# A change to a kernel

A Trainium2 kernel in raw Bass. Each change is traced through the code before it is run; then its result is given, and at the end why.

## The inputs

From the reference program:

~~~python
D_MODEL = 1024
BATCH = 1
SEQ = 512
DEPTH = 2
DEC_BATCH = 8
DEC_SEQ = 4
PAST_LEN = 2048
PAGE_SIZE = 128
HEAD_DIM = 64
N_Q_HEADS = 12
N_KV_HEADS = 4
GQA_GROUP = N_Q_HEADS // N_KV_HEADS
WINDOW = 128
Q_BLOCK = WINDOW
ROPE_THETA = 10000.0
CONV_CH = N_Q_HEADS * HEAD_DIM
CONV_W = 3
N_MEM = 256
N_X_HEADS = 4
X_DIM = N_X_HEADS * HEAD_DIM
D_FF = 4 * D_MODEL
N_MIXERS = 2
N_ATT_LAYERS = (DEPTH + 1) // 2
N_CONV_LAYERS = DEPTH // 2
ATT_IN = N_Q_HEADS * HEAD_DIM + 2 * N_KV_HEADS * HEAD_DIM + X_DIM
CONV_IN = 3 * CONV_CH + X_DIM
MIX_OUT = CONV_CH + X_DIM
EPS = 1e-6
NEG = -1e30
kernel_name = "hybrid_swa_sink_shortconv_memxattn_step"
_drawn_inputs = setup_inputs
def setup_inputs(seed: int = 0) -> dict:
    key = jax.random.key(seed)
    ks = jax.random.split(key, 24)
    f32 = jnp.float32
    def nrm(k, shape, scale=1.0):
        return jax.random.normal(k, shape, f32) * scale
    def gain(k, shape):
        return 1.0 + 0.05 * jax.random.normal(k, shape, f32)
    return {
        "x_prompt": nrm(ks[0], (BATCH, SEQ, D_MODEL)),
        "x_sample": nrm(ks[1], (DEC_BATCH, DEC_SEQ, D_MODEL)),
        "mem_prompt": nrm(ks[2], (BATCH, N_MEM, D_MODEL)),
        "cache_swa_k": nrm(ks[3], (N_ATT_LAYERS, DEC_BATCH, WINDOW, N_KV_HEADS, HEAD_DIM)),
        "cache_swa_v": nrm(ks[4], (N_ATT_LAYERS, DEC_BATCH, WINDOW, N_KV_HEADS, HEAD_DIM)),
        "state_conv": nrm(ks[5], (N_CONV_LAYERS, DEC_BATCH, CONV_W - 1, CONV_CH)),
        "cache_mem_k": nrm(ks[6], (DEPTH, DEC_BATCH, N_MEM, N_X_HEADS, HEAD_DIM)),
        "cache_mem_v": nrm(ks[7], (DEPTH, DEC_BATCH, N_MEM, N_X_HEADS, HEAD_DIM)),
        "norm_mix": gain(ks[8], (DEPTH, D_MODEL)),
        "w_in_att": nrm(ks[9], (N_ATT_LAYERS, D_MODEL, ATT_IN), D_MODEL ** -0.5),
        "q_norm_att": gain(ks[10], (N_ATT_LAYERS, HEAD_DIM)),
        "k_norm_att": gain(ks[11], (N_ATT_LAYERS, HEAD_DIM)),
        "sinks": nrm(ks[12], (N_ATT_LAYERS, N_Q_HEADS), 0.5),
        "w_in_conv": nrm(ks[13], (N_CONV_LAYERS, D_MODEL, CONV_IN), D_MODEL ** -0.5),
        "conv_w": nrm(ks[14], (N_CONV_LAYERS, CONV_W, CONV_CH), CONV_W ** -0.5),
        "norm_mem": gain(ks[15], (DEPTH, D_MODEL)),
        "w_mem_kv": nrm(ks[16], (DEPTH, D_MODEL, 2 * X_DIM), D_MODEL ** -0.5),
        "q_norm_x": gain(ks[17], (DEPTH, HEAD_DIM)),
        "k_norm_x": gain(ks[18], (DEPTH, HEAD_DIM)),
        "w_out": nrm(ks[19], (DEPTH, MIX_OUT, D_MODEL), MIX_OUT ** -0.5),
        "norm_mlp": gain(ks[20], (DEPTH, D_MODEL)),
        "w_up": nrm(ks[21], (DEPTH, D_MODEL, D_FF), D_MODEL ** -0.5),
        "w_down": nrm(ks[22], (DEPTH, D_FF, D_MODEL), D_FF ** -0.5),
    }
def setup_inputs(seed=0):
    import zlib
    import numpy as np
    out = dict(_drawn_inputs(seed))
    spreads = {}
    factors = {'q_norm_att': 5.609, 'sinks': 8.0, 'q_norm_x': 8.0}
    for name, (base, spread) in spreads.items():
        noise = np.random.default_rng([zlib.crc32(name.encode()), seed]).standard_normal(out[name].shape)
        drawn = base * np.exp(spread * noise) if base else spread * noise
        out[name] = __import__('jax').numpy.asarray(drawn.astype(out[name].dtype))
    for name, factor in factors.items():
        out[name] = (out[name] * factor).astype(out[name].dtype)
    return out
~~~

## The kernel

This version passes the check below. Parts that the changes do not touch are left out, as marked.

~~~python
from contextlib import ExitStack
import numpy as np
import concourse.bass as bass
from concourse import mybir
D = 1024
SEQ = 512
SB, ST = 8, 4
NS = SB * ST
NT = SEQ + NS
HALF = NT // 2
KC = D // 128
NMEM = 256
HD = 64
NQH, NKV, NXH = 12, 4, 4
GRP = NQH // NKV
# ... lines 16 to 23 left out
SCALE = HD ** -0.5
DUO = 256
Q_MEM, Q_ATT, Q_OUT0 = 0, 2, 5
Q_MLP0 = 7
Q_CONV = Q_MLP0 + 4 * GROUPS
Q_OUT1 = Q_CONV + 5
Q_MLP1 = Q_OUT1 + 2
# ... lines 31 to 46 left out
def build_kernel(nc, xT, memT, wst, cst, rope, swakT, swav, xkT, xv, yT, o_kp, o_vp, o_cp, o_mk, o_mv,
# ... lines 48 to 58 left out
    X, _ = place("x_res", [128, KC, NT])
# ... lines 60 to 80 left out
    rstd, at_rstd = place("rstd", [128, NT])
    ptx, _ = place("ptx", [128, 2, 256], at=at_rstd)
    psq, at_psq = place("psq", [128, NT])
    pacc, _ = place("pacc", [128, NT])
# ... lines 85 to 115 left out
    with ExitStack() as ctx:
        def sem(name):
            return ctx.enter_context(nc.semaphore(name))
        zps = [ctx.enter_context(nc.psum_tensor(f"zps{i}", [128, 2, 512], f32)) for i in range(2)]
        tps = ctx.enter_context(nc.psum_tensor("tps", [128, 2, 512], f32))
        ops = ctx.enter_context(nc.psum_tensor("ops", [128, 2, 512], f32))
        w_in = [sem(f"w_in{d}") for d in range(2)]
        w_his = [sem(f"w_his{d}") for d in range(2)]
        w_his_half, w_los_half = sem("w_his_half"), sem("w_los_half")
        w_los = [sem(f"w_los{d}") for d in range(2)]
        z_full = [sem(f"z_full{s}") for s in range(2)]
        z_free = [sem(f"z_free{s}") for s in range(2)]
        ld = {n: sem("ld_" + n) for n in ("con", "con2", "mem0", "mem1", "x", "rope", "kt", "vb", "kx0", "kx1", "vx0", "vx1")}
        m_hi, m_full, m_los = sem("m_hi"), sem("m_full"), [sem(f"m_lo{l}") for l in range(2)]
        a_his, a_los = sem("a_his"), sem("a_los")
        sq_acc, pool_ch = sem("sq_acc"), sem("pool_chain")
        s_full, s_sd, s_rstd = sem("s_full"), sem("s_sd"), sem("s_rstd")
        n_sq, n_ms, n_sd, n_out = (sem("n_" + s) for s in ("sq", "ms", "sd", "out"))
        r_sw, r_out = [sem(f"r_sw{i}") for i in range(2)], sem("r_out")
        v_t, v_out = sem("v_t"), sem("v_out")
        ch = sem("dve_chain")
        u_sq, u_hi, u_lo = sem("u_sq"), sem("u_hi"), sem("u_lo")
        w_sum12, w_sum34, w_sum1, w_sum2 = sem("w_sum12"), sem("w_sum34"), sem("w_sum1"), sem("w_sum2")
# ... lines 139 to 144 stand in the diff
        y_mul, u_sq2 = sem("y_mul"), sem("u_sq2")
        g_s, g_max, g_exp, g_r, g_p, g_pv, g_t, g_pt, g_o, g_ohi, g_olo = (
            sem("g_" + s) for s in ("s", "max", "exp", "r", "p", "pv", "t", "pt", "o", "ohi", "olo"))
        qp_rdy, kt_new = sem("qp_rdy"), sem("kt_new")
        c_o, c_tail, c_read, c_hi, c_lo = (sem("c_" + s) for s in ("o", "tail", "read", "hi", "lo"))
        b_out, kp_out, win_out, vn_out, stored = (sem(s) for s in ("b_out", "kp_out", "win_out", "vn_out", "stored"))
        y_out, st_rdy = sem("y_out"), sem("st_rdy")
# ... lines 152 to 167 left out
        def taken(eng, q, p):
            eng.wait_ge(z_free[p % 2], q * 2 + (p // 2 + 1))
# ... lines 170 to 176 stand in the diff
        X_STEP = {1: 1, 5: 2, 6: 3, 2: 4, 3: 4, 7: 5, 4: 3}
        def w_form(part, f, n=1):
            return wf_hl[part][:, f:f + n, :, :]
# ... lines 180 to 182 left out
        def w_block(d, row, col):
            return stage[:, d].rearrange("p (a b) n -> p a b n", b=2)[:, :, col, row * 128:(row + 1) * 128]
        def bank_b(n):
            return zps[n % 2][:, 0, 0:HALF]
# ... lines 187 to 213 left out
        def norm_panel(n):
            kind, l, i = NORMS[n]
            q0 = {"mem": l, "att": Q_ATT, "qx": Q_ATT if l == 0 else Q_CONV}[kind]
            return q0 + i // 4, i % 4
# ... lines 218 to 235 left out
        def scaled(j, p):
            done = [scaled_by(i, u) for i in range(j) for u in range(2 * pairs(i))] + [scaled_by(j, u) for u in range(2 * p + 2)]
            return done.count("pool"), done.count("dve")
# ... lines 239 to 309 left out
        def _(sp):
# ... lines 311 to 314 left out
            def weights(q0, q1):
                with sp.Fori(q0, q1) as q:
# ... lines 317 to 321 left out
            weights(1, Q_OUT0 + 1)
# ... lines 323 to 336 left out
            weights(Q_OUT0 + 1, QUADS)
        @block.tensor
        def _(pe):
# ... lines 340 to 343 left out
            def panel(q, p, hi, lo, c0=0, c1=NT, ready=None, guard=True, order=range(KC), between=None):
# ... lines 345 to 347 left out
                elif p % 2 == 0 or not guard:
# ... lines 349 to 353 left out
                for j, k in enumerate(order):
# ... lines 355 to 361 left out
                    if j == KC - 1:
                        mm.then_inc(z_full[slot], 1)
# ... lines 364 to 370 stand in the diff
                for h in range(parts):
                    mm = pe.matmul(tps[:, h, 0:w], ones, pacc[:, h * w:(h + 1) * w], start=True, stop=True)
# ... lines 373 to 383 left out
            def turn_memv(n):
                l, c = n // 2, n % 2
                taken(pe, Q_MEM + l, 2 + c)
# ... lines 387 to 391 left out
            def turn_v(c):
                taken(pe, Q_ATT + 2, 2 + c)
# ... lines 394 to 398 left out
            def score_pair(j, p):
# ... lines 400 to 404 left out
                if 0 <= n < 2:
                    taken(pe, Q_OUT0 - 1, 2 + n)
# ... lines 407 to 440 left out
            def turn_pair(j, p):
# ... lines 442 to 453 left out
                bank = tps[:, n % 2]
                for i in range(2):
                    u = 2 * p + i
                    for t in range(width(j) // 128):
                        mm = pe.transpose(bank[:, t * 256 + i * 128:t * 256 + (i + 1) * 128], sm[slot(j)][:, u, t * 128:(t + 1) * 128], ident)
                    if GR[j][0] == "ss":
                        mm = pe.transpose(bank[0:NS, 256 + i * 128:256 + (i + 1) * 128], sm[slot(j)][:, u, 160:192], ident)
# ... lines 461 to 527 left out
            def out_proj(q0, l, ready, order):
                for m in range(8):
                    if m == 0:
# ... lines 531 to 538 stand in the diff
                    for j, (pw, px) in enumerate(((0, 0), (0, 1), (1, 0))):
                        mm = pe.matmul(bank, wf_hl[pw][:, fw, a, :], x_form(l, px, fx, a)[:, 0, :], start=(begin and a == 0 and j == 0),
                                       stop=(a == KC // 2 - 1 and j == 2), skip_group_check=True)
                mm.then_inc(done, 1)
            def product_1(q, l, u, n, fresh):
                pe.wait_ge(w_lo_a11, u + 1)
                if n < 2:
# ... lines 546 to 552 stand in the diff
                    pe.wait_ge(z_free[n], q * 2)
                else:
# ... lines 555 to 560 stand in the diff
                pe.wait_ge(w_los[n % 2], q + (n // 2 + 1))
                if not early or n >= 2:
                    pe.wait_ge(c11_out, u - 1)
                product(2, bank_a(n), l, True, fresh, prod[2])
            def product_7(l, u, n, fresh):
                pe.wait_ge(w_lo_s34, u + 1)
                pe.wait_ge(u2_out, u + 1)
                product(7, bank_b(n), l, False, fresh, prod[7])
            def product_3(l, u, n, fresh):
                pe.wait_ge(u5_out, u + 1)
                product(3, bank_c(n), l, False, fresh, z_full[0])
            def product_4(l, u, n, fresh):
                pe.wait_ge(c22_out, u + 1)
                product(4, bank_b(n), l, False, fresh, z_full[1])
            def mlp_group(q, l, u0, early=False, fresh=False, stat=None):
# ... lines 576 to 590 stand in the diff
                    colsum(stat, NT)
                for m in range(8):
                    if m == 0:
                        pe.wait_ge(z_free[1], q * 2 + 3)
                    panel(q + (2 + m // 4), m % 4, *act_hl[l], ready=(lambda k: (u_lo, u0 * 2 + (k + 1))) if m == 0 else None)
            def mlp(q0, l, stat):
                mlp_group(q0, l, 16 * l, early=l == 0, fresh=True, stat=stat)
                with nc.Fori(1, GROUPS, engines=[mybir.EngineType.PE], hint_back_edge=True) as g:
                    mlp_group(g * 4 + q0, l, g * 4 + 16 * l)
# ... lines 600 to 626 left out
            out_proj(Q_OUT0, 0, lambda k: (g_olo, O0_READY[k]), range(KC))
            mlp(Q_MLP0, 0, 3)
# ... lines 629 to 652 left out
            out_proj(Q_OUT1, 1, lambda j: (c_lo, j + 1), O1_ORDER)
            mlp(Q_MLP1, 1, 5)
        @block.vector
        def _(dve):
            chained = [0]
            def link(ins):
                chained[0] += 1
                ins.then_inc(ch, 1)
# ... lines 661 to 667 left out
            def lo_s12(u):
                dve.wait_ge(w_hi_s12, u + 1)
                dve.tensor_tensor(w_form(1, W_S1, 2), wsum[:, 0:2], w_form(0, W_S1, 2).bitcast(f32), ALU.subtract).then_inc(w_lo_s12, 1)
# ... lines 671 to 676 stand in the diff
                dve.wait_ge(w_hi_s34, u + 1)
# ... lines 678 to 684 stand in the diff
                dve.wait_ge(w_his[d], q + (n // 2 + 1))
                src = stage[:, d].rearrange("p (a b) (f n) -> p b f a n", b=2, f=2)[:, 1]
                dve.tensor_tensor(w_form(1, W_A12, 2), src, w_form(0, W_A12, 2).bitcast(f32), ALU.subtract).then_inc(w_los[d], 1)
            def take_scaled(q, p, out, cols=NT):
                full(dve, q, p)
                if cols > 512:
                    ins = dve.tensor_tensor(halves(out), zp(p % 2), halves(rstd[:, :]), ALU.mult)
                else:
                    ins = dve.tensor_tensor(out, zps[p % 2][:, 0, 0:cols], rstd[:, 0:cols], ALU.mult)
                ins.then_inc(z_free[p % 2], 1)
            def inv_rms(n, cols):
                dve.wait_ge(s_sd, n)
                dve.reciprocal(rstd[:, 0:cols], tmp[:, 2, 0:cols]).then_inc(s_rstd, 1)
                dve.wait_ge(s_rstd, n)
            def head_norm(n):
# ... lines 700 to 702 left out
                taken(dve, *norm_panel(n))
# ... lines 704 to 712 left out
            def norm_lo(n, k, norm):
                dve.wait_ge(a_his, 4 * n + k + 1)
                hi, lo = act_hl[NORM_TO[n]]
                dve.scalar_tensor_tensor(out=lo[:, k, :], in0=X[:, k, :], scalar=gain(norm, k),
                                         in1=hi[:, k, :].bitcast(f32), op0=ALU.mult, op1=ALU.subtract).then_inc(a_los, 1)
            def residual(q, m):
# ... lines 719 to 721 left out
                dve.tensor_tensor(halves(X[:, m, :]), zp(p % 2), halves(X[:, m, :]), ALU.add).then_inc(z_free[p % 2], 1)
            def scaled_residual(q, m):
                p = m % 4
                full(dve, q + m // 4, p)
                dve.tensor_tensor(halves(tmp[:, 0, :]), zp(p % 2), halves(rstd[:, :]), ALU.mult).then_inc(y_mul, 1)
                return p
            def max_pair(j, p):
# ... lines 729 to 731 left out
                elif p == 0:
                    dve.wait_ge(g_s, PAIR0[j + 1])
                before = j - 3 if j < G_L1 else max(j - 2, G_L1 - 1)
                if p == 0 and before >= 0:
                    dve.wait_ge(g_t, PAIR0[before + 1])
# ... lines 737 to 739 left out
                for hf in range(2):
# ... lines 741 to 743 left out
                    elif kind == "ss":
# ... lines 745 to 747 left out
                    first = 3.0e38 if n0 is None else nsink[:, n0 + u:n0 + u + 1]
                    ins = dve.tensor_tensor_reduce(out=sm[b][:, u, 0:w], in0=score_cols(j, p, hf), in1=mask, scale=-SCALE, scalar=first,
                                                   op0=ALU.add, op1=ALU.min, accum_out=st[:, b, 0, u:u + 1])
                ins.then_inc(g_max, 1)
# ... lines 752 to 762 left out
            def product_lo(n):
                dve.wait_ge(g_ohi, n + 1)
                hi, lo = act_hl[0]
                for dst, src in product_parts(n):
                    ins = dve.tensor_tensor(dst(lo, 0), src, dst(hi, 0).bitcast(f32), ALU.subtract)
                ins.then_inc(g_olo, 1)
            def attention_0():
                for j in range(1, G_L1 + 4):
                    if j == J_SX[0]:
                        split_lo(Q_OUT0, 0)
# ... lines 773 to 781 left out
            def raw_even(l, norm, a):
                x = X[:, 2 * a, :]
# ... lines 784 to 788 left out
            def raw_odd(l, norm, a):
                x0, x1, g0, g1 = X[:, 2 * a, :], X[:, 2 * a + 1, :], gain(norm, 2 * a), gain(norm, 2 * a + 1)
# ... lines 791 to 793 left out
                link(dve.scalar_tensor_tensor(out=x_tmp(a, T_D6), in0=x0[:, 0:HALF], scalar=g0, in1=x_tmp(a, T_D7),
                                              op0=ALU.mult, op1=ALU.add))
                dve.scalar_tensor_tensor(out=x_tmp(a, T_T4), in0=x1[:, 0:HALF], scalar=g1, in1=x_tmp(a, T_D6),
                                         op0=ALU.mult, op1=ALU.subtract).then_inc(x_raw, 2)
            def form_lo(l, norm, a, step):
                dve.wait_ge(x_his, 20 * l + 5 * a + step)
                by2 = (lambda t: t.rearrange("p (f t) -> p f t", f=2))
                f, n, src, by = {1: (X_B11, 1, X[:, 2 * a, 0:HALF].unsqueeze(1), gain(norm, 2 * a)),
                                 2: (X_D5, 1, x_tmp(a, T_D5).unsqueeze(1), 1.0),
                                 3: (X_D6, 2, by2(tmp[:, 3 * (a % 2) + 1, :]), -1.0),
                                 4: (X_B21, 2, by2(X[:, 2 * a + 1, :]), gain(norm, 2 * a + 1)),
# ... lines 805 to 819 stand in the diff
                    if m % 2 == 0:
                        raw_even(l, norm, a)
                        form_lo(l, norm, a, 1)
                        form_lo(l, norm, a, 2)
                    else:
# ... lines 825 to 830 stand in the diff
                dve.tensor_tensor(lo[:, m, :], tmp[:, 3 + m % 2, :], hi[:, m, :].bitcast(f32),
                                  ALU.subtract).then_inc(u_lo, 1)
            def take_c11(u, n):
                dve.wait_ge(t1_out, u + 1)
                dve.wait_ge(prod[2], u + 1)
                dve.tensor_tensor(half_tmp(0, 0), bank_a(n), t1_buf(n), ALU.add).then_inc(c11_out, 1)
            def take_c12(q, u, n):
                dve.wait_ge(u2_out, u + 1)
                dve.wait_ge(z_full[0], q * 2 + (n + 1))
                dve.tensor_tensor(half_tmp(0, 1), bank_c(n), u2_buf(n), ALU.add).then_inc(z_free[0], 1)
            def take_c22(u, n):
                dve.wait_ge(u5_out, u + 1)
                dve.wait_ge(prod[7], u + 1)
                dve.tensor_tensor(c22_buf, bank_b(n), u5_buf, ALU.add).then_inc(c22_out, 1)
                dve.wait_ge(c22_out, u + 1)
                dve.scalar_tensor_tensor(out=half_tmp(4, 1), in0=c22_buf, scalar=0.0, in1=c22_buf, op0=ALU.min,
                                         op1=ALU.mult).then_inc(h2_out, 1)
            def mean_square(n):
                dve.wait_ge(s_full, n)
                dve.tensor_scalar(halves(tmp[:, 0, :]), tps[:, :, 0:HALF], 1.0 / D, EPS, ALU.mult, ALU.add).then_inc(s_sd, 1)
                dve.wait_ge(s_sd, n)
                dve.reciprocal(rstd[:, :], tmp[:, 0, :]).then_inc(s_rstd, 1)
                dve.wait_ge(s_rstd, n)
            def mlp_group(q, l, u0, y0, stat=None, then=None, more=True):
                for n in range(4):
# ... lines 856 to 878 stand in the diff
                    mean_square(stat)
                for m in range(8):
                    if m < 6:
                        split_next(q + (2 + m // 4), m % 4)
                    elif m == 6 and more:
# ... lines 884 to 889 stand in the diff
                    dve.wait_ge(y_mul, y0 + (m + 1))
                    dve.tensor_tensor(X[:, m, :], tmp[:, 0, :], X[:, m, :], ALU.add).then_inc(z_free[p % 2], 1)
                    dve.wait_ge(z_free[p % 2], (q + (2 + m // 4)) * 2 + (p // 2 + 1))
                    if then:
                        norm_lo(then[0], m, then[1])
            def mlp(q0, l, stat, then):
                mlp_group(q0, l, 16 * l, 32 * l, stat=stat)
                with dve.Fori(1, GROUPS - 1) as g:
                    mlp_group(g * 4 + q0, l, g * 4 + 16 * l, g * 8 + 32 * l)
                g = GROUPS - 1
                mlp_group(q0 + 4 * g, l, 16 * l + 4 * g, 32 * l + 8 * g, then=then, more=False)
# ... lines 901 to 910 left out
            for half, made, done in ((0, w_his_half, w_los_half), (1, w_his[0], w_los[0])):
                dve.wait_ge(made, 1)
                c = slice(half * 128, half * 128 + 128)
                dve.tensor_tensor(w_lo[:, 0, :, c], stage[:, 0, :, c], w_hi[:, 0, :, c].bitcast(f32), ALU.subtract).then_inc(done, 1)
# ... lines 915 to 947 left out
            out_proj(Q_OUT0, 0, 2)
            mlp(Q_MLP0, 0, 3, (2, 1))
# ... lines 950 to 1006 left out
        def _(act):
            sd_free = [None]
            def copy(out, in_, **kw):
                return act.activation(out, in_, ACT.Copy, **kw)
            def split_hi(q, d, first=False):
# ... lines 1012 to 1014 left out
                copy(w_hi[:, d], stage[:, d]).then_inc(w_his[d], 1)
# ... lines 1016 to 1031 left out
            def square(n):
                taken(act, *norm_panel(n))
                if n >= 2:
                    act.wait_ge(n_ms, n - 1)
                act.activation(tmp[:, n % 2, 0:norm_cols(n)], norm_src(n), ACT.Square).then_inc(n_sq, 1)
            def norm_hi(n, k, norm):
                copy(act_hl[NORM_TO[n]][0][:, k, :], X[:, k, :], scale=gain(norm, k)).then_inc(a_his, 1)
            def exp_pair(j, p):
                b, w = slot(j), width(j) + (first_sink(j) is not None)
                act.wait_ge(g_max, PAIR0[j] + p + 1)
                for hf in range(2):
                    u = unit(j, p, hf)
                    ins = act.activation(sm[b][:, u, 0:w], sm[b][:, u, 0:w], ACT.Exp, bias=st[:, b, 0, u:u + 1],
                                         scale=-1.0, accum_out=st[:, b, 1, u:u + 1])
                if p == pairs(j) - 1:
                    ins.then_inc(g_exp, 1)
            def probs_out(j, p):
# ... lines 1049 to 1051 left out
                bank = tps[:, n % 2].rearrange("p (t c) -> p t c", t=2)
                if kind == "ss":
                    copy(pts[:, 0, c], bank[:, 0])
                    ins = copy(pts[0:NS, 1, c], bank[0:NS, 1])
                elif j == J_SX[0]:
                    ins = copy(ptx[:, :, :], bank)
                elif width(j) == 128:
                    ins = copy(pt[:, j % 2, 0, c], bank[:, 0])
                else:
                    ins = copy(pt[:, j % 2, :, c], bank)
                ins.then_inc(g_pt, 1)
            def product_out(n):
# ... lines 1064 to 1066 left out
                for dst, src in product_parts(n):
                    ins = copy(dst(act_hl[0][0], 0) if n < P_L0 else dst(ocross, 6), src)
                ins.then_inc(g_ohi, 1)
            def turned_v(c):
                act.wait_ge(v_t, 5 + c)
                copy(vp[:, :, c * 128:(c + 1) * 128], ops[:, 0, :].rearrange("p (t d) -> p t d", t=4))
                copy(vn[0:NS, c * 128:(c + 1) * 128], ops[0:NS, 1, 0:128]).then_inc(v_out, 1)
# ... lines 1074 to 1085 left out
            def form_hi(l, norm, a, step):
# ... lines 1087 to 1091 left out
                f, n, src, by = {1: (X_B11, 1, X[:, 2 * a, 0:HALF].unsqueeze(1), gain(norm, 2 * a)),
                                 2: (X_D5, 1, x_tmp(a, T_D5).unsqueeze(1), 1.0),
                                 3: (X_D6, 2, by2(tmp[:, 3 * (a % 2) + 1, :]), -1.0),
# ... lines 1095 to 1117 stand in the diff
                if n == 0:
                    act.wait_ge(z_full[1], q * 2)
                else:
                    act.wait_ge(z_full[0], q * 2 + n)
# ... lines 1122 to 1132 stand in the diff
                act.wait_ge(w_in[d], (q + n // 2) * 16 + 16)
                act.wait_ge(z_full[1], q * 2 + n)
                src = stage[:, d].rearrange("p (a b) (f n) -> p b f a n", b=2, f=2)[:, 1]
                copy(w_form(0, W_A12, 2), src).then_inc(w_his[d], 1)
            def copy_t1(u, n, early):
                if not early or n >= 2:
                    act.wait_ge(c11_out, u - 1)
                act.wait_ge(prod[1], u + 1)
                copy(t1_buf(n), bank_b(n)).then_inc(t1_out, 1)
            def copy_u5(u, n, early):
                if not early or n >= 1:
                    act.wait_ge(c22_out, u)
                act.wait_ge(prod[5], u + 1)
                copy(u5_buf, bank_c(n)).then_inc(u5_out, 1)
            def copy_u2(q, u, n):
                if n >= 2:
                    act.wait_ge(z_free[0], q * 2 + (n - 1))
                else:
                    act.wait_ge(z_free[0], q * 2)
                act.wait_ge(prod[6], u + 1)
                copy(u2_buf(n), bank_b(n)).then_inc(u2_out, 1)
            def squared_1(q, u, h, n, early):
                if not early or n >= 1:
                    act.wait_ge(u_lo, h - 1)
                act.wait_ge(z_free[0], q * 2 + (n + 1))
                act.activation(tmp[:, 3, :], tmp[:, 0, :], ACT.Relu).then_inc(u_relu, 1)
                act.wait_ge(u_relu, u + 1)
                act.activation(tmp[:, 3, :], tmp[:, 3, :], ACT.Square).then_inc(u_sq, 1)
            def hidden_1_hi(l, u, n):
                act.wait_ge(u_sq, u + 1)
                copy(act_hl[l][0][:, 2 * n, :], tmp[:, 3, :]).then_inc(u_hi, 1)
            def relu_21(q, h, n, early):
                if not early or n >= 1:
                    act.wait_ge(u_lo, h)
                act.wait_ge(z_full[1], q * 2 + (n + 1))
                act.activation(half_tmp(4, 0), bank_b(n), ACT.Relu, scale=-1.0).then_inc(z_free[1], 1)
            def square_21(q, u, n):
                act.wait_ge(z_free[1], q * 2 + (n + 1))
                act.activation(half_tmp(4, 0), half_tmp(4, 0), ACT.Square).then_inc(u_sq2, 1)
            def hidden_2_hi(q, l, u, n):
# ... lines 1173 to 1199 stand in the diff
                        hidden_2_hi(q, l, u - 1, n - 1)
                    if n < 3:
                        copy_t1(u + 1, n + 1, early)
                    if n < 2:
                        hi_a11(q, u + 2, n + 2)
                squared_1(q, u0 + 3, u0 * 2 + 6, 3, early)
                relu_21(q, u0 * 2 + 6, 3, early)
                hidden_1_hi(l, u0 + 3, 3)
                square_21(q, u0 + 3, 3)
                hidden_2_hi(q, l, u0 + 3, 3)
                for m in range(8):
                    if m < 6:
                        split_next(q + (2 + m // 4), m % 4)
# ... lines 1213 to 1218 stand in the diff
                        taken(act, q + 2 + m // 4, m % 4)
                        norm_hi(then[0], m, then[1])
                    if last:
# ... lines 1222 to 1228 stand in the diff
                mlp_group(q0 + 4 * g, l, 16 * l + 4 * g, then=then, last=last, more=False)
            def memory_hi(l, k):
                copy(act_hl[1][0][:, k, l * NMEM:(l + 1) * NMEM], memx[:, k, :], scale=gain(4 + l, k)).then_inc(m_hi, 1)
# ... lines 1232 to 1238 left out
            def memory_full(k):
                act.wait_ge(sq_acc, 1)
                copy(msq[:, k, :], memx[:, k, :], scale=gain(5, k)).then_inc(m_full, 1)
# ... lines 1242 to 1247 left out
            act.dma_start(X[:, :, :], xT).then_inc(ld["x"], 16)
# ... lines 1249 to 1252 left out
            copy(w_hi[:, 0, :, 0:128], stage[:, 0, :, 0:128]).then_inc(w_his_half, 1)
            copy(w_hi[:, 0, :, 128:DUO], stage[:, 0, :, 128:DUO]).then_inc(w_his[0], 1)
            memory_hi(1, 0)
            memory_hi(1, 1)
            split_hi(0, 1, first=True)
# ... lines 1258 to 1293 left out
            out_proj(Q_OUT0, 0, 2)
            mlp(Q_MLP0, 0, (2, 1), False)
            def mixer_hi(n):
# ... lines 1297 to 1301 left out
                copy(act_hl[1][0][:, c, :], oconv[:, c, :] if c < 6 else ocross[:, c - 6, :]).then_inc(c_hi, 1)
# ... lines 1303 to 1323 left out
            full(act, Q_OUT1 - 1, 3)
# ... lines 1325 to 1328 left out
            out_proj(Q_OUT1, 1, 3)
            mlp(Q_MLP1, 1, None, True)
            act.wait_ge(y_out, 16 * 8)
        @block.gpsimd
        def _(pool):
            n_chain = [0]
            def link(ins):
                n_chain[0] += 1
                ins.then_inc(pool_ch, 1)
                pool.wait_ge(pool_ch, n_chain[0])
            def sums_12(q, u, n):
                d = n % 2
                pool.wait_ge(w_in[d], (q + n // 2) * 16 + 16)
                if not isinstance(u, int) or u > 0:
                    pool.wait_ge(w_lo_s12, u)
                    pool.wait_ge(w_sum34, u)
                pool.tensor_tensor(wsum[:, 0], w_block(d, 1, 0), w_block(d, 1, 1), ALU.add).then_inc(w_sum1, 1)
                pool.wait_ge(w_sum1, u + 1)
                pool.tensor_tensor(wsum[:, 1], wsum[:, 0], w_block(d, 0, 0), ALU.add).then_inc(w_sum12, 1)
            def up_sums(q0, l):
                for n in range(1, 4):
                    sums_12(q0, 16 * l + n, n)
# ... lines 1351 to 1362 stand in the diff
                for k in range(KC):
                    before(k)
                    x = src[:, k, 0:cols]
                    if k == 0:
                        link(pool.tensor_tensor(pacc[:, 0:cols], x, x, ALU.mult))
                        continue
                    link(pool.tensor_tensor(psq[:, 0:cols], x, x, ALU.mult))
                    ins = pool.tensor_tensor(pacc[:, 0:cols], pacc[:, 0:cols], psq[:, 0:cols], ALU.add)
# ... lines 1371 to 1377 stand in the diff
                    ins = pool.tensor_copy(dst[r, h // 2, :, h * 4:h * 4 + 4],
                                           src(h // 2)[r, SEQ:NT].rearrange("p (b t) -> p b t", b=SB))
                ins.then_inc(qp_rdy, 1)
            def scale(j):
# ... lines 1382 to 1384 left out
                for u in range(2 * pairs(j)):
                    if scaled_by(j, u) == "dve":
                        continue
                    ins = pool.tensor_scalar(sm[at][:, u, 0:w], sm[at][:, u, 0:w], st[:, at, 2, u:u + 1], None, ALU.mult)
                    if kind != "ss":
                        ins.then_inc(g_p, 1)
                if kind == "ss":
                    link(ins)
# ... lines 1393 to 1401 left out
            for n in (4, 2):
                link(pool.tensor_tensor(msq[:, 0:n, :], msq[:, 0:n, :], msq[:, n:2 * n, :], ALU.add))
            pool.tensor_tensor(pacc[:, 0:NMEM], msq[:, 0, :], msq[:, 1, :], ALU.add).then_inc(sq_acc, 1)
# ... lines 1405 to 1409 left out
            sum_squares(2, X, NT, lambda k: None)
# ... lines 1411 to 1416 left out
            for r in range(8):
# ... lines 1418 to 1421 left out
                pool.tensor_tensor(z, z, other, ALU.add).then_inc(r_out, 1)
# ... lines 1423 to 1429 left out
            for c in range(6):
                for hf in range(2):
                    r, at = slice(64 * hf, 64 * hf + 64), (hf * GRP + c % GRP) * ST
                    ins = pool.tensor_copy(qs[r, c // GRP, :, at:at + ST],
                                           z0[r, 2 + c, SEQ:NT].rearrange("p (b t) -> p b t", b=SB))
            ins.then_inc(qp_rdy, 1)
            spread_queries(lambda hp: z0[:, 8 + hp, :], qpad0)
            pool.wait_ge(qp_rdy, 2)
            for j in range(G_L1):
# ... lines 1439 to 1443 left out
                    pool.wait_ge(g_o, PRODUCT.index(("ss", 0, 1)) + 1)
                    pool.dma_start(kxs[1][:, :, :, :], xkT[0, 1]).then_inc(ld["kx1"], 16)
# ... lines 1446 to 1452 stand in the diff
                pool.dma_start(kxs[i][:, :, :, :], xkT[1, i]).then_inc(ld[f"kx{i}"], 16)
            sum_squares(4, X, NT, lambda k: taken(pool, Q_CONV - 2 + k // 4, k % 4))
# ... lines 1455 to 1463 left out
            pool.wait_ge(c_tail, CONVC)
            pool.tensor_copy(stails[:, :, :, :], sconv[:, :, :, ST:ST + 2]).then_inc(st_rdy, 1)
# ... lines 1466 to 1472 stand in the diff
            pool.wait_ge(kp_out, 16)
            pool.wait_ge(stored, 16 * 4)
# ... lines 1475 to 1569 left out
~~~

## The check

Each version is built for the chip and then run in the instruction-level simulator with its race detector on. The run must end, and the outputs must be finite and agree with the reference within bounds. A version can fail by a data race, a semaphore race, a deadlock, NaN or inf, wrong values, a read of memory that it has not written, or a refusal by the build. The simulator fills memory that was never written with NaN and refuses most reads of bytes that still belong to an earlier tile.

## Change 1, to the kernel above

~~~diff
--- before.py
+++ after.py
@@ -139,6 +139,7 @@
         w_hi_a11, w_hi_s12, w_hi_s34 = (sem("w_hi_" + s) for s in ("a11", "s12", "s34"))
         w_lo_a11, w_lo_s12, w_lo_s34 = (sem("w_lo_" + s) for s in ("a11", "s12", "s34"))
         x_raw, x_his, x_los = sem("x_raw"), sem("x_his"), sem("x_los")
+        x_sq, x_add = sem("x_sq"), sem("x_add")
         prod = {i: sem(f"prod_{i}") for i in (1, 2, 5, 6, 7)}
         t1_out, u2_out, u5_out = sem("t1_out"), sem("u2_out"), sem("u5_out")
         c11_out, c12_out, c22_out, h2_out, u_relu = (sem(s) for s in ("c11_out", "c12_out", "c22_out", "h2_out", "u_relu"))
@@ -170,7 +171,7 @@
         def next_duo(q, p):
             nq, nd = (q, 1) if p == 0 else (q + 1, 0)
             return None if isinstance(nq, int) and nq >= QUADS else (nq, nd)
-        W_A11, W_S1, W_S2, W_A12, W_A22, W_S3, W_S4 = 0, 1, 2, 4, 5, 6, 7
+        W_A11, W_S1, W_S2, W_A12, W_A22, W_S3, W_S4 = (0, 3), 1, 2, 4, 5, 6, 7
         X_D5, X_D7, X_B21, X_B22, X_D6, X_T4, X_B11 = range(7)
         PRODUCTS = {1: (W_A11, X_B11), 2: (W_A12, X_B21), 3: (W_S4, X_B22), 4: (W_A22, X_T4), 5: (W_S1, X_D5),
                     6: (W_S2, X_D6), 7: (W_S3, X_D7)}
@@ -364,7 +365,10 @@
                     if between is not None:
                         between(j, mm)
             def colsum(n, cols):
-                pe.wait_ge(sq_acc, n)
+                if n in (3, 5):
+                    pe.wait_ge(x_add, 7 * (n // 5 + 1))
+                else:
+                    pe.wait_ge(sq_acc, n if n < 3 else 3)
                 take(tfree)
                 parts = 2 if cols > 512 else 1
                 w = cols // parts
@@ -531,8 +535,9 @@
                         panel(q0, 0, *act_hl[l], ready=ready, order=order)
                     else:
                         panel(q0 + m // 4, m % 4, *act_hl[l])
-            def product(i, bank, l, begin, fresh, done):
+            def product(i, bank, l, begin, fresh, done, n=0):
                 fw, fx = PRODUCTS[i]
+                fw = fw[n % 2] if i == 1 else fw
                 for a in range(KC // 2):
                     if fresh:
                         pe.wait_ge(x_los, 20 * l + 5 * a + X_STEP[i])
@@ -546,7 +551,7 @@
                     pe.wait_ge(z_free[n], q * 2)
                 else:
                     pe.wait_ge(z_free[1], q * 2 + (n - 1))
-                product(1, bank_b(n), l, True, fresh, prod[1])
+                product(1, bank_b(n), l, True, fresh, prod[1], n)
             def product_5(q, l, u, n, fresh):
                 pe.wait_ge(w_lo_s12, u + 1)
                 if n < 2:
@@ -555,6 +560,7 @@
                     pe.wait_ge(z_free[0], q * 2 + (n - 1))
                 product(5, bank_c(n), l, True, fresh, prod[5])
             def product_6(l, u, n, fresh):
+                pe.wait_ge(w_lo_s12, u + 1)
                 pe.wait_ge(t1_out, u + 1)
                 product(6, bank_b(n), l, False, fresh, prod[6])
             def product_2(q, l, u, n, fresh, early):
@@ -576,15 +582,18 @@
                 product_1(q, l, u0, 0, fresh)
                 for n in range(4):
                     u, new = u0 + n, fresh and n == 0
-                    product_5(q, l, u, n, new)
-                    product_6(l, u, n, new)
-                    if n < 3:
+                    if n == 0:
+                        product_5(q, l, u, n, new)
+                        product_6(l, u, n, new)
                         product_1(q, l, u + 1, n + 1, False)
                         product_7(l, u, n, new)
-                        product_2(q, l, u, n, new, early)
                     else:
-                        product_2(q, l, u, n, new, early)
+                        product_6(l, u, n, new)
+                        product_5(q, l, u, n, new)
                         product_7(l, u, n, new)
+                        if n < 3:
+                            product_1(q, l, u + 1, n + 1, False)
+                    product_2(q, l, u, n, new, early)
                     product_3(l, u, n, new)
                     product_4(l, u, n, new)
                 if stat:
@@ -671,6 +680,8 @@
             def sums_34(u, n):
                 d = n % 2
                 dve.wait_ge(w_sum12, u + 1)
+                if not isinstance(u, int) or u > 0:
+                    dve.wait_ge(w_lo_s34, u)
                 dve.tensor_tensor(wsum[:, 2], w_block(d, 0, 0), w_block(d, 1, 0), ALU.add)
                 dve.tensor_tensor(wsum[:, 3], wsum[:, 1], w_block(d, 0, 1), ALU.add).then_inc(w_sum34, 1)
             def lo_s34(u):
@@ -678,7 +689,7 @@
                 dve.tensor_tensor(w_form(1, W_S3, 2), wsum[:, 2:4], w_form(0, W_S3, 2).bitcast(f32), ALU.subtract).then_inc(w_lo_s34, 1)
             def lo_a11(u, n):
                 dve.wait_ge(w_hi_a11, u + 1)
-                dve.tensor_tensor(w_form(1, W_A11)[:, 0], w_block(n % 2, 0, 0), w_form(0, W_A11)[:, 0].bitcast(f32),
+                dve.tensor_tensor(w_form(1, W_A11[n % 2])[:, 0], w_block(n % 2, 0, 0), w_form(0, W_A11[n % 2])[:, 0].bitcast(f32),
                                   ALU.subtract).then_inc(w_lo_a11, 1)
             def lo_a12_a22(q, n):
                 d = n % 2
@@ -805,15 +816,16 @@
                                  5: (X_D7, 1, x_tmp(a, T_D7).unsqueeze(1), 1.0)}[step]
                 dve.scalar_tensor_tensor(out=x_form(l, 1, f, a, n), in0=src, scalar=by, in1=x_form(l, 0, f, a, n).bitcast(f32),
                                          op0=ALU.mult, op1=ALU.subtract).then_inc(x_los, 1)
+            def add_square(l, k):
+                dve.wait_ge(x_sq, 8 * l + k + 1)
+                if k > 1:
+                    dve.wait_ge(x_add, 7 * l + k - 1)
+                ins = dve.tensor_tensor(pacc[:, :], pacc[:, :], (psq, rstd)[k % 2][:, :], ALU.add).then_inc(x_add, 1)
             def out_proj(q0, l, norm):
                 u0 = 16 * l
                 for m in range(8):
                     if m < 6:
                         split_next(q0 + m // 4, m % 4)
-                    elif m == 6:
-                        lo_s12(u0)
-                        lo_a11(u0, 0)
-                        sums_34(u0, 0)
                     residual(q0, m)
                     taken(dve, q0 + m // 4, m % 4)
                     a = m // 2
@@ -825,6 +837,14 @@
                         raw_odd(l, norm, a)
                         for step in (3, 4, 5):
                             form_lo(l, norm, a, step)
+                    if m == 5:
+                        sums_34(u0, 0)
+                    if m == 6:
+                        lo_a11(u0, 0)
+                        lo_s12(u0)
+                        lo_a11(u0 + 1, 1)
+                    if 1 <= m < 7:
+                        add_square(l, m)
             def hidden_lo(l, u, m):
                 dve.wait_ge(u_hi, u + 1)
                 hi, lo = act_hl[l]
@@ -856,23 +876,24 @@
                     u = u0 + n
                     lo_s34(u)
                     lo_a12_a22(q, n)
-                    if n == 0:
-                        lo_a11(u + 1, 1)
-                    else:
+                    if n < 3:
+                        sums_34(u + 1, n + 1)
+                    if stat and n == 1:
+                        add_square(l, 7)
+                    if n:
                         hidden_lo(l, u0 * 2 + 2 * (n - 1), 2 * (n - 1))
+                    take_c22(u, n)
                     if n < 3:
                         lo_s12(u + 1)
+                        if n:
+                            hidden_lo(l, u0 * 2 + 2 * (n - 1) + 1, 2 * (n - 1) + 1)
                     else:
                         split_lo(q + 2, 0)
-                    if n:
-                        hidden_lo(l, u0 * 2 + 2 * (n - 1) + 1, 2 * (n - 1) + 1)
-                    take_c22(u, n)
-                    if n < 3:
-                        sums_34(u + 1, n + 1)
                     take_c11(u, n)
                     if n < 2:
                         lo_a11(u + 2, n + 2)
                     take_c12(q, u, n)
+                hidden_lo(l, u0 * 2 + 5, 5)
                 for i in range(2):
                     hidden_lo(l, u0 * 2 + 6 + i, 6 + i)
                 if stat:
@@ -884,6 +905,8 @@
                         lo_s12(u0 + 4)
                         lo_a11(u0 + 4, 0)
                         sums_34(u0 + 4, 0)
+                    if m == 7 and more:
+                        lo_a11(u0 + 5, 1)
                     elif m == 6:
                         split_next(q + (2 + m // 4), m % 4)
                     p = scaled_residual(q + 2, m)
@@ -1095,23 +1118,30 @@
                                  4: (X_B21, 2, by2(X[:, 2 * a + 1, :]), gain(norm, 2 * a + 1)),
                                  5: (X_D7, 1, x_tmp(a, T_D7).unsqueeze(1), 1.0)}[step]
                 copy(x_form(l, 0, f, a, n), src, scale=by).then_inc(x_his, 1)
+            def square_x(l, k):
+                if k >= 3:
+                    act.wait_ge(x_add, 7 * l + k - 2)
+                act.activation((pacc if k == 0 else (psq, rstd)[k % 2])[:, :], X[:, k, :], ACT.Square).then_inc(x_sq, 1)
             def out_proj(q0, l, norm):
                 for m in range(8):
                     if m < 6:
                         split_next(q0 + m // 4, m % 4)
-                    else:
-                        if m == 6:
-                            hi_s12(q0 + 2, 16 * l, 0)
-                            hi_a11(q0 + 2, 16 * l, 0)
                     taken(act, q0 + m // 4, m % 4)
                     for step in ((1, 2), (3, 4, 5))[m % 2]:
                         form_hi(l, norm, m // 2, step)
+                    if m == 6:
+                        hi_a11(q0 + 2, 16 * l, 0)
+                        hi_s12(q0 + 2, 16 * l, 0)
+                        hi_a11(q0 + 2, 16 * l + 1, 1)
+                    if m < 7:
+                        square_x(l, m)
             def hi_s12(q, u, n):
                 act.wait_ge(w_sum12, u + 1)
                 if n == 0:
                     act.wait_ge(z_full[1], q * 2 - 1)
                 else:
                     act.wait_ge(prod[6], u)
+                    act.wait_ge(prod[5], u)
                 copy(w_form(0, W_S1, 2), wsum[:, 0:2]).then_inc(w_hi_s12, 1)
             def hi_s34(q, u, n):
                 act.wait_ge(w_sum34, u + 1)
@@ -1122,11 +1152,11 @@
                 copy(w_form(0, W_S3, 2), wsum[:, 2:4]).then_inc(w_hi_s34, 1)
             def hi_a11(q, u, n):
                 act.wait_ge(w_in[n % 2], (q + n // 2) * 16 + 16)
-                if n == 0:
+                if n < 2:
                     act.wait_ge(z_full[1], q * 2 - 1)
                 else:
-                    act.wait_ge(prod[1], u)
-                copy(w_form(0, W_A11)[:, 0], w_block(n % 2, 0, 0)).then_inc(w_hi_a11, 1)
+                    act.wait_ge(prod[1], u - 1)
+                copy(w_form(0, W_A11[n % 2])[:, 0], w_block(n % 2, 0, 0)).then_inc(w_hi_a11, 1)
             def hi_a12_a22(q, u, n):
                 d = n % 2
                 act.wait_ge(w_sum34, u + 1)
@@ -1173,27 +1203,31 @@
                 act.wait_ge(h2_out, u + 1)
                 act.wait_ge(u_sq2, u + 1)
                 copy(act_hl[l][0][:, 2 * n + 1, :], tmp[:, 4, :]).then_inc(u_hi, 1)
-            def mlp_group(q, l, u0, early=False, then=None, last=False, more=True):
+            def mlp_group(q, l, u0, early=False, stat=False, then=None, last=False, more=True):
                 for n in range(4):
-                    u = u0 + n
+                    u, h = u0 + n, u0 * 2 + 2 * (n - 1)
+                    hi_s34(q, u, n)
                     if n == 0:
                         copy_t1(u, 0, early)
-                    hi_s34(q, u, n)
-                    if n:
-                        squared_1(q, u - 1, u0 * 2 + 2 * (n - 1), n - 1, early)
-                        relu_21(q, u0 * 2 + 2 * (n - 1), n - 1, early)
+                    else:
+                        squared_1(q, u - 1, h, n - 1, early)
                     hi_a12_a22(q, u, n)
                     if n == 0:
-                        hi_a11(q, u + 1, 1)
+                        copy_u5(u, n, early)
+                        copy_u2(q, u, n)
                     else:
+                        copy_u2(q, u, n)
+                        relu_21(q, h, n - 1, early)
                         hidden_1_hi(l, u - 1, n - 1)
-                    copy_u5(u, n, early)
-                    copy_u2(q, u, n)
+                        copy_u5(u, n, early)
+                    if stat and n == 0:
+                        square_x(l, 7)
                     if n < 3:
                         hi_s12(q, u + 1, n + 1)
                     else:
                         act.wait_ge(w_in[0], (q + 2) * 16 + 16)
                         act.wait_ge(prod[6], u + 1)
+                        act.wait_ge(prod[5], u + 1)
                         copy(w_hi[:, 0], stage[:, 0]).then_inc(w_his[0], 1)
                     if n:
                         square_21(q, u - 1, n - 1)
@@ -1213,6 +1247,7 @@
                     elif m == 6 and more:
                         hi_s12(q + 4, u0 + 4, 0)
                         hi_a11(q + 4, u0 + 4, 0)
+                        hi_a11(q + 4, u0 + 5, 1)
                     elif m == 6:
                         split_next(q + (2 + m // 4), m % 4)
                     if then is not None:
@@ -1222,7 +1257,7 @@
                         taken(act, q + 2 + m // 4, m % 4)
                         act.dma_start(yT[:, m, :], X[:, m, :]).then_inc(y_out, 16)
             def mlp(q0, l, then, last):
-                mlp_group(q0, l, 16 * l, early=l == 0)
+                mlp_group(q0, l, 16 * l, early=l == 0, stat=True)
                 with act.Fori(1, GROUPS - 1) as g:
                     mlp_group(g * 4 + q0, l, g * 4 + 16 * l)
                 g = GROUPS - 1
@@ -1351,12 +1386,6 @@
                 with pool.Fori(1, GROUPS) as g:
                     for n in range(4):
                         sums_12(g * 4 + q0, g * 4 + (16 * l + n), n)
-            def with_sums(q0, l, q):
-                def before(k):
-                    if k == 6:
-                        sums_12(q0, 16 * l, 0)
-                    taken(pool, q + k // 4, k % 4)
-                return before
             def sum_squares(n, src, cols, before):
                 if n > 1:
                     pool.wait_ge(s_full, n - 1)
@@ -1371,7 +1400,7 @@
                     if k < KC - 1:
                         link(ins)
                 ins.then_inc(sq_acc, 1)
-                pool.wait_ge(sq_acc, n)
+                pool.wait_ge(sq_acc, n if n < 3 else 3)
             def spread_queries(src, dst):
                 for h in range(4):
                     r = slice(64 * (h % 2), 64 * (h % 2) + 64)
@@ -1446,7 +1475,7 @@
                 if j == J_SX[0]:
                     for i in range(2):
                         pool.dma_start(vxs[i][:, :, :, :], xv[0, i]).then_inc(ld[f"vx{i}"], 16)
-            sum_squares(3, X, NT, with_sums(Q_MLP0, 0, Q_OUT0))
+            sums_12(Q_MLP0, 0, 0)
             up_sums(Q_MLP0, 0)
             pool.wait_ge(z_full[1], (Q_CONV - 2) * 2)
             for i in range(2):
@@ -1466,7 +1495,7 @@
             pool.dma_start(o_cp, tails[:, :, :]).then_inc(b_out, 16)
             pool.wait_ge(st_rdy, 1)
             pool.dma_start(o_cs, stails[:, :, :, :]).then_inc(b_out, 16)
-            sum_squares(5, X, NT, with_sums(Q_MLP1, 1, Q_OUT1))
+            sums_12(Q_MLP1, 16, 0)
             up_sums(Q_MLP1, 1)
             pool.wait_ge(vn_out, 32)
             pool.wait_ge(b_out, 32)
~~~

### Trace

1. Hunks, in order.
 - Semaphores `x_sq`, `x_add` are added. `W_A11` becomes forms (0, 3).
 - PE: `colsum` waits are changed. `product` picks an A11 form by `n % 2`. `product_6` gains a wait on `w_lo_s12`. For n >= 1 the order becomes 6, 5, 7, 1 (only if n < 3), 2, 3, 4.
 - DVE: `sums_34` gains a wait on `w_lo_s34`. `add_square` on `pacc`, `psq`, `rstd` is new. `out_proj` orders sums_34 at m=5 and lo_a11, lo_s12, lo_a11 at m=6. In `mlp_group`, `take_c22` moves before the odd `hidden_lo`, and `if m == 7 and more` is inserted.
 - ACT: `square_x` is new. `hi_a11` runs two units ahead. `hi_s12` waits on `prod[5]`. The per-n order changes.
 - Pool: sum_squares 3 and 5 are removed, and plain `sums_12` calls replace them. The `sq_acc` waits are clamped.

2. Form 3. The other forms are 1, 2 and 4 to 7, so no form of the group owns 3. Does the out_proj weight half still use it? `hi_a11` with n < 2 waits `z_full[1] >= q*2 - 1`, which is panel 1 of quad q-1, the last reader of its duo 0. For n=2, `prod[1] >= u - 1` with u = u0+2 means product_1 of u0 is done, the last reader of form 0. At n=3, `copy(w_hi[:, 0], ...)` waits for prod[6] and prod[5] of that unit; product_1 of that unit was issued earlier, and MATMULs complete in program order (the Trainium skill, TensorE page). This closes.

3. Squares. Each k waits `x_sq >= 8l+k+1`. ACT at k=3 overwrites `rstd` after `x_add >= 7l+1`, the addition that read k=1. At k=4, `x_add >= 7l+2` frees `psq`. k=7 waits for 5, and its addition runs in DVE n=1. `colsum(3)` waits 7 and `colsum(5)` waits 14. Additions are k=1..7, seven per layer. The counts close. Other users of the `psq` bytes stand in left-out lines.

4. `sq_acc`. The increments are now memory 1, n=2 gives 2, and n=4 gives 3. The waits `n if n < 3 else 3` agree.

5. Sums. `sums_12(Q_MLP1, 16, 0)` waits `w_lo_s12 >= 16` and `w_sum34 >= 16`; layer 0 gives 16 of each. In out_proj, DVE waits at m=5 for w_sum12, which Pool raises after `w_in[0]`, without the waits on `w_lo_s12` and `w_sum34` when u=0. At m=6 ACT makes a11, s12, a11 and DVE takes them in that order. `sums_34(u+1)` waits `w_lo_s34 >= u+1`, given by the `lo_s34(u)` just issued. Closed.

6. PE and ACT in group 0, n=1. PE: product_6 needs t1_out (given at the end of ACT n=0), then product_5, then product_7 needs w_lo_s34 and u2_out. ACT: hi_s34, squared_1, hi_a12_a22, copy_u2, relu_21, hidden_1_hi, copy_u5, hi_s12, square_21, hidden_2_hi. squared_1 needs `z_free[0] >= q*2+1` from take_c12 at n=0, and relu_21 needs product_4 of n=0. No cycle appears.

7. Row 4 of `tmp`. In `mlp_group` the writers are `relu_21` and `square_21` into `half_tmp(4, 0)`, and `take_c22` into `half_tmp(4, 1)`. The readers there are `square_21`, in place, ACT `copy(act_hl[l][0][:, 2 * n + 1, :], tmp[:, 4, :])` and DVE `hidden_lo`, which reads `tmp[:, 3 + m % 2, :]`, row 4 for odd m. The definition of `half_tmp` is left out, but `squared_1` reads `tmp[:, 0, :]` as the pair made by `half_tmp(0, 0)` and `half_tmp(0, 1)`. Row 4 is likewise read whole, and in `mlp_group` its second half has no other printed writer. Does anything hold unit 1's `take_c22` back until unit 0's row has been read?
 - Before the change, DVE at n=1 issued `hidden_lo(..., 1)`, waiting `u_hi >= u0*2+2`, before `take_c22(u0+1, 1)`. That wait covered ACT's read.
 - After the change, DVE at n=1 runs lo_s34, lo_a12_a22, sums_34, add_square(7), `hidden_lo(0)`, then `take_c22(u0+1, 1)`. Only afterwards come lo_s12 and `hidden_lo(1)`.
 - With u0=0, the waits before the write are `u_hi >= 1` (hidden_1_hi), `u5_out >= 2`, `prod[7] >= 2` and `c22_out >= 2`.
 - ACT issues copy_u5 before `hi_s12(u0+2)`, square_21 and hidden_2_hi(u0), so u5_out says nothing of that later read. product_7 waits for w_lo_s34 and u2_out, both raised earlier too.
 Nothing orders DVE's write of unit 1 into row 4 against ACT's read of unit 0 from the same bytes. Moreover, the later `hidden_lo(1)` subtracts from a row whose second half already belongs to unit 1, so the value would also be wrong. The pattern repeats at n=2 and n=3; the odd lo for 5 comes after the loop, behind `take_c22` of n=3.

8. Could ACT's read be ordered before the write through product_5 or 6? Those wait on w_lo_s12 of unit 1, made at n=0, on `t1_out` of unit 1 and on the bank free `z_free[1] >= q*2`. None follows hidden_2_hi(u0), which stands after them in ACT's queue. The suspicion stands.

9. Down-projection tail. The new DVE chain is `elif m == 6 and more:` ..., then a fresh `if m == 7 and more:` whose `elif m == 6:` calls `split_next(q + 3, 2)`. With more=True and m=6, both blocks now run. ACT keeps its old chain and makes no such split. `next_duo` gives (q+4, 0). The bodies of `split_next` and `split_lo` are left out. If the split waits for `w_his[0]` of quad q+4, that increment comes from ACT `hi_a12_a22` in the next group, behind `copy_t1`, behind product_1, which waits `z_free[0] >= q*2`. DVE raises that only in its m=6 residual addition, after the split. That would be a deadlock, at the end of group 0.

10. ACT tail. `hi_a11(u0+5, 1)` at m=6 needs `w_in[1]` for quad q+4. Stage 1 is released by the m=4 split, so this closes. DVE's matching `lo_a11` is at m=7.

11. Ranking. The unordered pair on row 4 is met in the first group at n=1, before the tail of step 9. It follows from printed waits on every schedule, whichever access lands first. The stall at m=6 comes later and rests partly on an unseen body. The wrong second half is a consequence of the same move. The forecast is that the race detector reports ACT's `hidden_2_hi` read against DVE's `take_c22` write first.

Verdict before the run: it fails with a data race (chance of passing: 4 in 100).

### Result

The version failed with a data race.

~~~text
RaceCondition: Single-core race (core 0)
WRITE(tmp_74) without proper synchronization with prior op READ(tmp_74) which is Activation instruction #292, but this WRITE is only synchronized with Activation instructions through #289.
Prior Instruction I-9604 : ACT Activation wait:S[u_sq2]>=1 out=[dt.float32r@act0_hi_50_set+544:[[4352, 128], [1, 544]]] in=[dt.float32@tmp_74_set+2176:[[3264, 128], [1, 544]], 0, 1, 0] func=ActivationFunctionType.Copy  update:S[u_hi]++1
Current Instruction I-7566 : DVE TensorScalarPtr wait:S[c22_out]>=2 out=[dt.float32@tmp_74_set+2448:[[3264, 128], [1, 272]]] in=[dt.float32@tmp_74_set+816:[[3264, 128], [1, 272]], 0, dt.float32@tmp_74_set+816:[[3264, 128], [1, 272]]] op0=AluOpType.min reverse0=False op1=AluOpType.mult reverse1=False apply_transpose=False is_tensor_scalar_addr=False is_scalar_tensor_tensor=True is_tensor_tensor_scan=False negate_second_output=False  update:S[h2_out]++1
~~~

## Trying a fix

Step 7's pair: `hidden_2_hi`, ACT #292, reads tmp_74+2176 over 544 elements; `take_c22`, I-7566, writes its second half at +2448, synchronized only through #289. Both hidden lows must precede `take_c22` at n = 1 to 3. Step 9's broken `elif` chain is mended too.

~~~diff
--- before.py
+++ after.py
@@ -883,9 +883,8 @@
                     if n:
                         hidden_lo(l, u0 * 2 + 2 * (n - 1), 2 * (n - 1))
+                        hidden_lo(l, u0 * 2 + 2 * (n - 1) + 1, 2 * (n - 1) + 1)
                     take_c22(u, n)
                     if n < 3:
                         lo_s12(u + 1)
-                        if n:
-                            hidden_lo(l, u0 * 2 + 2 * (n - 1) + 1, 2 * (n - 1) + 1)
                     else:
                         split_lo(q + 2, 0)
@@ -894,5 +893,4 @@
                         lo_a11(u + 2, n + 2)
                     take_c12(q, u, n)
-                hidden_lo(l, u0 * 2 + 5, 5)
                 for i in range(2):
                     hidden_lo(l, u0 * 2 + 6 + i, 6 + i)
@@ -906,5 +904,5 @@
                         lo_a11(u0 + 4, 0)
                         sums_34(u0 + 4, 0)
-                    if m == 7 and more:
+                    elif m == 7 and more:
                         lo_a11(u0 + 5, 1)
                     elif m == 6:
~~~

The odd `hidden_lo` waits for `u_hi` from `hidden_2_hi`, so `take_c22` now follows both readers of row 4. ACT reaches that increment with, among other waits, `c22_out` of the previous unit and `prod[5]`, `prod[6]` of this one, and none of its waits needs this unit's `take_c22`, so no cycle appears. The count of `u_lo` stays eight per group. The `elif` removes the extra split at m = 6. Left-out bank and buffer definitions could still hide a second race. Chance of passing: 82 in 100.

The patched version passed the check.

The run confirms that the patched order passes; it was not run on a chip, and the `elif` edit is not proven alone. The patch cures the fault but gives up part of the change: the whole of `take_c22`, with its `c22_out`, waits again for the odd `hidden_lo`. The sentence of the try that begins "Both hidden lows must precede" is too strong: only the odd one reads row 4, and only the `half_tmp(4, 1)` write needs to follow it.

## Why change 1 failed

The deciding rule, that a write needs a wait covering the other engine's earlier read, is the message's. The Trainium skill's overview page says that engines synchronize only through semaphores, and calls unsynchronized concurrent access to the same memory a hazard. Before the change, the `u_hi` wait in the odd `hidden_lo`, issued ahead of the write, covered that read.

A chip would compute wrong values: even if ACT reads in time, the later odd `hidden_lo` takes the next unit's second half from the row (from the code, not run).

The trace in hindsight. The forecast was right, and step 7 decided it, with the same engines, row and missing wait as the message. Its list of the waits before the write is incomplete: those inside `lo_s34`, `lo_a12_a22`, `sums_34` and `add_square` also stand ahead of it, and none of them covers the read.

Step 7 took the layout of `half_tmp` from `squared_1`, as the definition is left out; the message's offsets settle it.

Step 9 named a second fault and rested partly on the unseen body of `split_next`. The double branch at m=6 is certain from the printed lines; the stall was not run. The patched version makes the line `elif m == 7 and more:`, so that `elif m == 6:` belongs to the old chain again. The result does not settle whether it would have hung.

To carry over. When one engine's queue is reordered, list for each moved write the waits that used to stand ahead of it, those inside other helpers included, and check that the earlier reads of those bytes, by any other engine and by the same one, still come before it.
